# A change to a kernel

A Trainium2 kernel in raw Bass. Each change is traced through the code before it is run; then its result is given, and at the end why.

## The inputs

From the reference program:

~~~python
D_MODEL = 2048
BATCH = 1
SEQ = 256
DEPTH = 1
D_POOL = D_MODEL // 2
POOL_WINDOWS = (2, 4, 8, 16)
POOL_GROUPS = len(POOL_WINDOWS)
POOL_GW = D_POOL // POOL_GROUPS
D_HGRN = D_MODEL // 2
HGRN_HEAD_DIM = 128
HGRN_HEADS = D_HGRN // HGRN_HEAD_DIM
CHUNK = 64
D_IN = D_POOL + 4 * D_HGRN + 2 * D_MODEL
D_FF = ((8 * D_MODEL // 3 + 127) // 128) * 128
CONV_WIDTH = 3
PLE_DIM = 256
EPS = 1e-6
kernel_name = "hybrid_pool_hgrn2_gated_block"
_drawn_inputs = setup_inputs
def setup_inputs(seed: int = 0) -> dict:
    key = jax.random.key(seed)
    ks = jax.random.split(key, 24)
    f32 = jnp.float32
    def nrm(k, shape, scale):
        return jax.random.normal(k, shape, f32) * scale
    L = DEPTH
    return {
        "x": nrm(ks[0], (BATCH, SEQ, D_MODEL), 1.0),
        "p": nrm(ks[1], (DEPTH, BATCH, SEQ, PLE_DIM), 1.0),
        "ln_mix_w": 1.0 + nrm(ks[2], (L, D_MODEL), 0.02),
        "w_in": nrm(ks[3], (L, D_MODEL, D_IN), D_MODEL ** -0.5),
        "pool_mix_w": nrm(ks[4], (L, POOL_GROUPS, POOL_GW, POOL_GW), POOL_GW ** -0.5),
        "pool_scale": 1.0 + nrm(ks[5], (L, D_POOL), 0.02),
        "hgrn_lb_logits": nrm(ks[6], (DEPTH + 1, D_HGRN), 0.1),
        "hgrn_norm_w": 1.0 + nrm(ks[7], (L, D_HGRN), 0.02),
        "w_branch_a": nrm(ks[8], (L, D_POOL, D_MODEL), D_POOL ** -0.5),
        "w_branch_b": nrm(ks[9], (L, D_HGRN, D_MODEL), D_HGRN ** -0.5),
        "w_out": nrm(ks[10], (L, D_MODEL, D_MODEL), D_MODEL ** -0.5),
        "ln_ffn_w": 1.0 + nrm(ks[11], (L, D_MODEL), 0.02),
        "w_up": nrm(ks[12], (L, D_MODEL, 2 * D_FF), D_MODEL ** -0.5),
        "conv_w": nrm(ks[13], (L, CONV_WIDTH, 2 * D_FF), CONV_WIDTH ** -0.5),
        "conv_b": nrm(ks[14], (L, 2 * D_FF), 0.01),
        "w_down": nrm(ks[15], (L, D_FF, D_MODEL), D_FF ** -0.5),
        "ln_ple_w": 1.0 + nrm(ks[16], (L, D_MODEL), 0.02),
        "w_ple_gate": nrm(ks[17], (L, D_MODEL, D_MODEL), D_MODEL ** -0.5),
        "w_ple": nrm(ks[18], (L, PLE_DIM, D_MODEL), PLE_DIM ** -0.5),
        "ln_final_w": 1.0 + nrm(ks[19], (D_MODEL,), 0.02),
    }
def setup_inputs(seed=0):
    import zlib
    import numpy as np
    out = dict(_drawn_inputs(seed))
    spreads = {}
    factors = {'ln_mix_w': 3.473,
     'pool_scale': 59.1,
     'hgrn_norm_w': 78.232,
     'ln_ffn_w': 14.316,
     'conv_b': 27.988,
     'ln_ple_w': 200.0,
     'ln_final_w': 24.504,
     'w_ple_gate': 22.832,
     'p': 8.0,
     'w_ple': 8.0}
    for name, (base, spread) in spreads.items():
        noise = np.random.default_rng([zlib.crc32(name.encode()), seed]).standard_normal(out[name].shape)
        drawn = base * np.exp(spread * noise) if base else spread * noise
        out[name] = __import__('jax').numpy.asarray(drawn.astype(out[name].dtype))
    for name, factor in factors.items():
        out[name] = (out[name] * factor).astype(out[name].dtype)
    return out
~~~

## The kernel

This version passes the check below. Parts that the changes do not touch are left out, as marked.

~~~python
from contextlib import ExitStack
import concourse.bass as bass
import numpy as np
from concourse import mybir
ALU = mybir.AluOpType
ACT = mybir.ActivationFunctionType
AX_X = mybir.AxisListType.X
F32 = mybir.dt.float32
F32R = mybir.dt.float32r
I32 = mybir.dt.int32
P = 128
SEQ = 256
TB = SEQ // P
D = 2048
KD = D // P
# ... lines 16 to 20 left out
CHUNK = 64
D_IN = D_POOL + 4 * D_HGRN + 2 * D
D_FF = ((8 * D // 3 + 127) // 128) * 128
KF = D_FF // P
PLE = 256
EPS = 1e-6
NCOL = 512
NQ = D // NCOL
FW = NCOL // 2
# ... lines 30 to 32 left out
RING = 4
# ... lines 34 to 36 left out
UD = (KF + 1) // 2
NUP = (D_FF + FW - 1) // FW
MIX = 10 * UK
WOUT = MIX + NQ * 2 * (UK + UB)
UP = WOUT + NQ * UK
DOWN = UP + NUP * UK
GATE = DOWN + NQ * UD
# ... lines 44 to 46 left out
C_UP = C_WOUT + NQ
C_DOWN = C_UP + NUP
# ... lines 49 to 61 left out
def out_slot(n):
    return WOUT + UK * (n + 1)
# ... lines 64 to 70 stand in the diff
    return gate_slot(n) + 1
def chunk_end(c):
# ... lines 73 to 78 left out
    if c < C_DOWN:
        return up_slot(c - C_UP)
# ... lines 81 to 87 stand in the diff
SQ_AT = 6
MS_AT = SQ_AT + 4
STORE0 = MS_AT + 3
AUX_USES = sorted(
# ... lines 92 to 96 left out
    + [(OBT[g], f"obT{g}") for g in range(2)]
    + [(END[8 + g] + 1 + MIX_LAG * k, f"{('uT', 'mix')[k]}{g}") for g in range(2) for k in range(2)]
# ... lines 99 to 105 stand in the diff
for _slot, _name in AUX_USES:
    AUX_AT.setdefault(_slot, []).append(_name)
assert len(AUX) == len(AUX_USES)
VECS = [("ln_mix", KD), ("ln_ffn", KD), ("ln_ple", KD), ("pool_scale", 8), ("hgrn_norm", 8), ("lb", 16)]
VCOL = {}
_n = 0
for _name, _rows in VECS:
    VCOL[_name] = _n
# ... lines 114 to 119 stand in the diff
FILL = 312
def plus(base, per, it):
    return base if it is None else it * per + base
def build(nc, x, x_t, p_t, vecs, convs, w_in, pool_mix_w, w_branch_a, w_branch_b, w_out, w_up, w_down,
          w_ple_gate, w_ple, ln_final_w, ident_c, levels_c, counts_c, out):
    with ExitStack() as ctx:
        def sem(name):
            return ctx.enter_context(nc.semaphore(name))
        def sb(name, shape, dt=F32, where=ctx):
            return where.enter_context(nc.sbuf_tensor(name, shape, dt))
        ident = sb("ident", [P, P])
# ... lines 131 to 143 left out
        x_tok = sb("x_tok", [P, TB, D])
        xT = sb("xT", [P, KD, 2, SEQ], F32R)
        xT_hi, xT_lo = xT[:, :, 0, :], xT[:, :, 1, :]
        raw = sb("raw", [P, RING, 2, NCOL])
        w_hi = sb("w_hi", [P, RING, 2, NCOL], F32R)
        w_lo = sb("w_lo", [P, RING, 2, NCOL], F32R)
# ... lines 150 to 186 left out
        ffn = ExitStack()
        aT_hi = sb("aT_hi", [P, KF, SEQ], F32R, ffn)
        aT_lo = sb("aT_lo", [P, KF, SEQ], F32R, ffn)
        up_tmp = ExitStack()
        z = sb("z", [P, 4, SEQ], F32, up_tmp)
        cv = sb("cv", [P, 4, SEQ], F32, up_tmp)
        act_sig = sb("act_sig", [P, 2, SEQ], F32, up_tmp)
# ... lines 194 to 206 stand in the diff
        raw_full = [sem(f"raw_full{r}") for r in range(RING)]
        hi_full = sem("hi_full")
        lo_full = sem("lo_full")
        units_done = sem("units_done")
        aux_ready = sem("aux_ready")
        x_in = [sem(f"x_in{i}") for i in range(UK)]
        raw_half = [sem(f"raw_half{r}") for r in range(RING)]
        junk_set, first_hi, hi_half, lo_half = map(sem, ("junk_set", "first_hi", "hi_half", "lo_half"))
        sq_part, sum_part = sem("sq_part"), sem("sum_part")
        const_in, vec_in, conv_in, tok_in, late_in, p_in, lnf_in, out_done = map(
            sem, ("const_in", "vec_in", "conv_in", "tok_in", "late_in", "p_in", "lnf_in", "out_done"))
        lb_ready, scan_keep_set, half_set = map(sem, ("lb_ready", "scan_keep_set", "half_set"))
        xT_hi_ready, xT_ready = map(sem, ("xT_hi_ready", "xT_ready"))
# ... lines 220 to 228 left out
        obT_hi_ready, obT_ready = map(sem, ("obT_hi_ready", "obT_ready"))
        pad_set, uT_ready, sums_ready, means_ready, dT_ready, yaT_hi_ready, yaT_ready = map(
            sem, ("pad_set", "uT_ready", "sums_ready", "means_ready", "dT_ready", "yaT_hi_ready", "yaT_ready"))
        gates_ready, gated, m_ready, mT_hi_ready, mT_ready = map(
            sem, ("gates_ready", "gated", "m_ready", "mT_hi_ready", "mT_ready"))
        x_new, sq_ready, ms_sum, ms_ready, root_ready, rstd_ready = map(
            sem, ("x_new", "sq_ready", "ms_sum", "ms_ready", "root_ready", "rstd_ready"))
        z_half, z_read, z_ready, conv0, conv1, conv2, sig_u, prod_u, act_ready, aT_hi_ready, aT_ready = map(
# ... lines 237 to 242 stand in the diff
        newton = sem("newton")
        def row_tiles(w):
            return w[0].rearrange("(k p) n -> p k n", p=P)
        w_in_v, w_a_v, w_b_v, w_out_v = map(row_tiles, (w_in, w_branch_a, w_branch_b, w_out))
        w_up_v, w_down_v, w_pg_v, w_ple_v = map(row_tiles, (w_up, w_down, w_ple_gate, w_ple))
        def aux_flat(name):
            return aux[:, AUX[name] % 2, :]
        def aux_blocks(name, n=4):
            return aux[:, AUX[name] % 2, 0:n * SEQ].rearrange("p (b t) -> p b t", t=SEQ)
        def aux_arrived(eng, name, it=None):
            eng.wait_ge(aux_ready, plus(AUX[name] + 1, 2, it))
        def chunk_done(eng, c, it=None):
# ... lines 255 to 260 stand in the diff
            banks = aux[:].rearrange("p a (b n) -> p (a b) n", n=NCOL) if j % 2 else main[:].rearrange("p a b n -> p (a b) n")
            return banks[:, b, :]
        def width_of(u, it):
            return 2 * LAST_FW if it is None and UP <= u < UP + UK else NCOL
        def cols(n):
            return slice(n * NCOL, (n + 1) * NCOL)
        def in_time(tb):
            return slice(2 * P - 1, P - 1, -1) if tb else slice(0, P)
# ... lines 269 to 282 left out
        @block.sync
        def _(sp):
# ... lines 285 to 290 stand in the diff
                sp.dma_start(raw[:, u % RING, 0:n, :], w[:, k:k + n, col:col + NCOL]).then_inc(raw_full[u % RING], 32)
            def up_unit(u, k, col, width, it=None):
                def src(c):
                    at = slice(c, c + width) if it is None else bass.ds(it * (2 * FW) + c, width)
                    return w_up_v[:, k:k + 2, at]
                slot_split(u, it)
                sp.dma_start(raw[:, u % RING, :, 0:width], src(col)).then_inc(raw_full[u % RING], 16)
                sp.dma_start(raw[:, u % RING, :, width:2 * width], src(D_FF + col)).then_inc(raw_full[u % RING], 16)
# ... lines 299 to 330 left out
            for n in range(NQ):
                for i in range(UK):
                    rows(u, w_out_v, 2 * i, n * NCOL)
# ... lines 334 to 338 left out
            with sp.Fori(0, UP_PAIRS) as it:
                for j in (2, 3):
# ... lines 341 to 359 stand in the diff
            out_v = out[0].rearrange("(b p) n -> p b n", p=P)
            def send(tb, at):
                sp.dma_start(out_v[:, tb, at], x_tok[:, tb, at]).then_inc(out_done, 16)
            sp.wait_ge(y_high, 2)
            send(0, slice(2 * NCOL, D))
            sp.wait_ge(y_low, 1)
            send(0, slice(0, 2 * NCOL))
            sp.wait_ge(y_high, 3)
# ... lines 368 to 376 left out
        def _(pe):
            def main_released(c):
                if c < 8:
                    g, k = c // 4, c % 4
                    pe.wait_ge((tok_ready, tok_ready, v_ready, g_ready)[k], (4 * g + 2, 4 * g + 4, 2 * g + 2, 2 * g + 2)[k])
                elif c < C_MIX:
                    pe.wait_ge(tok_ready, 8 + 2 * (c - 7))
                elif c < C_WOUT:
                    n, k = (c - C_MIX) // 4, (c - C_MIX) % 4
                    pe.wait_ge(gates_ready if k < 2 else gated, 4 * n + 2 * (k % 2 + 1))
                elif c < C_UP:
                    pe.wait_ge(x_new, 2 * (c - C_WOUT + 1))
# ... lines 389 to 395 stand in the diff
                kind, g = name.rstrip("0123456789."), name.split(".")[0][-1:]
# ... lines 397 to 399 left out
                elif kind == "qT":
                    pe.wait_ge(qT_ready, g + 1)
                elif kind == "fT":
# ... lines 403 to 411 left out
                elif kind == "obT":
                    pe.wait_ge(obT_ready, 4 * (g + 1))
                elif kind == "uT":
                    pe.wait_ge(uT_ready, g + 1)
                elif kind == "mix":
                    pe.wait_ge(yaT_ready, 4 * (g + 1))
                elif kind == "mT":
# ... lines 419 to 426 stand in the diff
                if AUX[name] >= 2:
                    aux_released(AUX_USES[AUX[name] - 2][1])
            def row_tile(u, c, i, n, hi, lo, k, a, tb, width=NCOL, tiles=2):
                acc = main_acc(c, tb, width)
                th = hi[:, k + a, tb * P:(tb + 1) * P]
                tl = lo[:, k + a, tb * P:(tb + 1) * P]
                wh = w_hi[:, u % RING, a, 0:width]
                wl = w_lo[:, u % RING, a, 0:width]
                first, end = i == 0 and a == 0, i == n - 1 and a == tiles - 1
# ... lines 436 to 438 left out
            def unit(u, c, i, n, hi, lo, k, it=None, width=NCOL, tiles=2):
                pe.wait_ge(lo_full, plus(u + 1, 2 * UK, it))
                for a in range(tiles):
                    for tb in range(TB):
                        mm = row_tile(u, c, i, n, hi, lo, k, a, tb, width, tiles)
                mm.then_inc(units_done, 1)
            def first_row_tile():
                wh, wl = w_hi[:, 0, 0, :], w_lo[:, 0, 0, :]
                th, tl = ([t[:, 0, tb * P:(tb + 1) * P] for tb in range(TB)] for t in (xT_hi, xT_lo))
# ... lines 448 to 457 left out
            def first_unit():
                first_row_tile()
                pe.wait_ge(xT_ready, 2)
                pe.wait_ge(lo_full, 1)
                for tb in range(TB):
                    mm = row_tile(0, 0, 0, UK, xT_hi, xT_lo, 0, 1, tb)
                mm.then_inc(units_done, 1)
            def chunk_unit(u, c, i, n, hi, lo, k, **more):
                if i == 0 and c >= 2:
                    main_released(c - 2)
# ... lines 468 to 473 stand in the diff
                    pe.wait_ge(z_read, plus(j, 2, it))
                if i == 0 and j == 0:
                    pe.wait_ge(x_new, 2 * (NQ - 1))
                def long_rows():
                    for a in range(2):
                        k = 2 * i + a
                        for b in range(blocks):
                            mm = pe.matmul(up_acc(j, b), w_hi[:, u % RING, a, b * P:(b + 1) * P],
                                           xT[:, k, :, :].rearrange("p h t -> p (h t)"), start=(k == 0), stop=(k == KD - 1))
                    return mm
                def short_rows():
                    for a in range(2):
                        k = 2 * i + a
                        for b in range(blocks):
                            mm = pe.matmul(up_acc(j, b)[:, 0:SEQ], w_lo[:, u % RING, a, b * P:(b + 1) * P], xT[:, k, 0, :],
                                           start=False, stop=False)
                    return mm
                if i % 2:
                    short_rows()
                    mm = long_rows()
                else:
                    long_rows()
                    mm = short_rows()
# ... lines 497 to 507 left out
            def transposes(name, src, n=4):
                dst = aux_blocks(name)
                for b in range(n):
                    for tb in range(TB):
                        at = in_time(tb) if name[:2] in ("mT", "uT") else slice(tb * P, (tb + 1) * P)
                        mm = pe.transpose(dst[:, b, at], src(b, tb), ident[:])
                mm.then_inc(aux_ready, 1)
            def x_block(n):
                return lambda b, tb: x_tok[:, tb, n * NCOL + b * P:n * NCOL + (b + 1) * P]
# ... lines 517 to 559 left out
            def side(name):
# ... lines 561 to 580 left out
                elif name[:3] == "mix":
                    pool_mix(int(name[3]))
                elif name == "ms":
                    token_sums()
                elif name[:2] == "mT":
                    pe.wait_ge(m_ready, int(name[2]) + 1)
                    transposes(name, tok_block(m_tok))
# ... lines 588 to 597 stand in the diff
                for _ in range(n):
                    pe.matmul(main[:, 0, 0, 0:P], junk[:, 0:P], junk[:, 0:P], start=True, stop=True)
# ... lines 600 to 604 left out
            for c in range(C_MIX):
                for i in range(c == 0, UK):
                    if c == 0:
# ... lines 608 to 613 left out
                        for tb in range(TB):
                            mm = row_tile(u, c, i, UK, xT_hi, xT_lo, 2 * i, 1, tb)
# ... lines 616 to 633 left out
            for i in range(UK):
                if i % 2 == 0:
                    pe.wait_ge(xT_ready, 4 * (NQ + i // 2 + 1))
# ... lines 637 to 641 left out
            with pe.Fori(0, UP_PAIRS) as it:
                for j in (2, 3):
# ... lines 644 to 655 stand in the diff
                    if n == 0 and i % 2 == 0:
                        pe.wait_ge(xT_ready, 4 * (2 * NQ + i // 2 + 1))
                    chunk_unit(u, c, i, UK, xT_hi, xT_lo, 2 * i)
# ... lines 659 to 661 left out
                if n < NQ - 1:
                    chunk_unit(u, c + 1, 0, 1, pT_hi, pT_lo, 0)
                    u += 1
            c = C_GATE + 2 * (NQ - 1)
            for tb in range(TB):
                for j in range(SPLIT_TB):
                    pe.wait_ge(lo_full, u + j + 1)
                    for a in range(2):
                        i = UK - SPLIT_TB + j
                        mm = row_tile(u + j, c, i, UK, xT_hi, xT_lo, 2 * i, a, tb)
# ... lines 672 to 675 left out
                if tb == 0:
                    for a in range(2):
                        mm = row_tile(u + SPLIT_TB, c + 1, 0, 1, pT_hi, pT_lo, 0, a, tb)
                    mm.then_inc(ple_done, 1)
                    continue
                for b in range(2):
                    if b:
                        pe.wait_ge(emb_ready, 2 * (NQ - 1) + 1)
                    acc = last_ple(b)
                    for a in range(2):
                        wh, wl = (w[:, (u + SPLIT_TB) % RING, a, b * FW:(b + 1) * FW] for w in (w_hi, w_lo))
                        th, tl = (t[:, a, tb * P:(tb + 1) * P] for t in (pT_hi, pT_lo))
                        pe.matmul(acc, th, wh, start=a == 0, stop=False)
                        pe.matmul(acc, th, wl, start=False, stop=False)
                        mm = pe.matmul(acc, tl, wh, start=False, stop=a == 1)
                    mm.then_inc(ple_done, 1)
        @block.scalar
        def _(ac):
            def split_hi(u, it=None):
                if u >= UNITS:
                    return
                ac.wait_ge(raw_full[u % RING], plus(32 * (u // RING + 1), 32 * (2 * UK // RING), it))
# ... lines 698 to 703 stand in the diff
                ac.wait_ge(rstd_ready, norm + 1)
                for tb in range(TB):
                    ac.activation(dst(tb), main_acc(c, tb), func, scale=rstd[:, norm, tb:tb + 1]).then_inc(done, 1)
            def x_hi(i):
                ac.wait_ge(x_in[i], 16)
# ... lines 709 to 717 stand in the diff
                if u >= RING:
                    ac.wait_ge(units_done, u - RING + 1)
                ac.activation(w_hi[:, u % RING, 0, :], raw[:, u % RING, 0, :], ACT.Copy).then_inc(hi_half, 1)
                ac.wait_ge(raw_full[u % RING], 32 * (u // RING + 1))
                ac.activation(w_hi[:, u % RING, 1, :], raw[:, u % RING, 1, :], ACT.Copy).then_inc(hi_full, 1)
            def square_rows(q):
                ac.wait_ge(xT_ready, 4 * (q + 1))
# ... lines 725 to 795 left out
            def up_post(j, i, it=None):
# ... lines 797 to 801 left out
                if i == 1:
                    ac.wait_ge(z_ready, plus(j + 1, 2, it))
                    for b in range(2 * nf):
                        f = up_tile(j) + b % nf + KF * (b // nf)
# ... lines 806 to 811 left out
                if i == 6:
# ... lines 813 to 824 stand in the diff
                if s == 9:
# ... lines 826 to 913 left out
            end_scale(1, cols(0))
            end_scale(1, cols(1))
        @block.vector
        def _(dve):
            def split_lo(u, it=None):
                if u >= UNITS:
# ... lines 920 to 925 stand in the diff
                dve.wait_ge(hi_half, u)
                dve.tensor_tensor(w_lo[:, u % RING, 0, :], raw[:, u % RING, 0, :], w_hi[:, u % RING, 0, :].bitcast(F32),
                                  ALU.subtract).then_inc(lo_half, 1)
                dve.wait_ge(hi_full, u + 1)
                dve.tensor_tensor(w_lo[:, u % RING, 1, :], raw[:, u % RING, 1, :], w_hi[:, u % RING, 1, :].bitcast(F32),
                                  ALU.subtract).then_inc(lo_full, 1)
            def sum_rows(q):
# ... lines 933 to 935 left out
                dve.tensor_tensor(x_raw[:, 0:4, :], x_raw[:, 0:4, :], x_raw[:, 4 * q:4 * q + 4, :], ALU.add).then_inc(sum_part, 1)
                if q == 3:
                    for n in (2, 1):
                        dve.wait_ge(sum_part, 5 - n)
                        dve.tensor_tensor(x_raw[:, 0:n, :], x_raw[:, 0:n, :], x_raw[:, n:2 * n, :], ALU.add).then_inc(sum_part, 1)
            def x_lo(i):
                for k in (2 * i, 2 * i + 1):
                    dve.wait_ge(xT_hi_ready, k + 1)
# ... lines 944 to 952 stand in the diff
            def step(ins):
# ... lines 954 to 956 left out
            def rsqrt(ms, first, tmp, dst, done):
                step(dve.tensor_tensor(tmp, first, first, ALU.mult))
                step(dve.scalar_tensor_tensor(out=tmp, in0=tmp, scalar=-0.5, in1=ms, op0=ALU.mult, op1=ALU.mult))
                dve.scalar_tensor_tensor(out=dst, in0=tmp, scalar=1.5, in1=first, op0=ALU.add, op1=ALU.mult).then_inc(done, 1)
# ... lines 961 to 1095 left out
            def up_post(j, i, it=None):
                nf = 2 if j else 1
                f0 = lambda f: slice(f, f + 1) if it is None else bass.ds(it * 4 + f, 1)
                if i == 0:
                    dve.wait_ge(z_half, plus(j + 1, 2, it))
                    zs, acc = z[:, 0:2 * nf, :], up_acc(j, slice(0, 2 * nf))
# ... lines 1102 to 1105 left out
                if i == 2:
                    dve.wait_ge(conv0, plus(j + 1, 2, it))
                    for tap, done in ((1, conv1), (0, conv2)):
# ... lines 1109 to 1114 left out
                        last_op.then_inc(done, 1)
# ... lines 1116 to 1120 left out
                    dve.tensor_tensor(act[:, 0:nf, :], act[:, 0:nf, :], act_sig[:, 0:nf, :], ALU.mult).then_inc(act_ready, 1)
                if i == 6:
# ... lines 1123 to 1134 stand in the diff
                    dve.wait_ge(vec_in, 16)
                    lbc = VCOL["lb"]
                    dve.tensor_tensor(lbT[:, 1, :], vecT[:, lbc:lbc + 8], vecT[:, lbc + 8:lbc + 16], ALU.subtract).then_inc(lb_ready, 1)
                if s == 10:
                    dve.wait_ge(lb_ready, 2)
                    dve.tensor_scalar(lbT[:, 1, :], lbT[:, 0, :], -1.0, 1.0, ALU.mult, ALU.add).then_inc(lb_ready, 1)
# ... lines 1141 to 1163 left out
                for n in range(NQ):
# ... lines 1165 to 1170 left out
                    if s == merge_slot(n, 3):
# ... lines 1172 to 1174 left out
                        dve.tensor_tensor(m_tok[:], sig_a[:], sig_b[:], ALU.add).then_inc(m_ready, 1)
                    if s == merge_slot(n, 3) + 2:
                        dve.wait_ge(mT_hi_ready, n + 1)
                        dve.tensor_tensor(mT_lo[:, 4 * n:4 * n + 4, :], aux_blocks(f"mT{n}"),
                                          mT_hi[:, 4 * n:4 * n + 4, :].bitcast(F32), ALU.subtract).then_inc(mT_ready, 1)
                    for norm, c, at, name, vec in ((1, C_WOUT + n, out_slot(n), f"x1T{n}", "ln_ffn"),
                                                   (2, C_DOWN + n, down_slot(n), f"x2T{n}", "ln_ple")):
                        if s == at:
# ... lines 1183 to 1190 stand in the diff
                                inverse_rms(norm)
                        if s == at + 2:
                            lo_blocks(name, xT_lo, xT_hi, 4 * n, VCOL[vec] + 4 * n, xT_hi_ready, xT_ready, 4 * (NQ * norm + n))
                    if s == ple_slot(n) and n < NQ - 1:
                        chunk_done(dve, C_GATE + 2 * n + 1)
                        for tb in range(TB):
                            dve.wait_ge(sig_ready, 2 * n + tb + 1)
                            dve.tensor_tensor(sig_g[:, tb, :], main_acc(C_GATE + 2 * n + 1, tb), sig_g[:, tb, :], ALU.mult).then_inc(emb_ready, 1)
# ... lines 1199 to 1283 left out
        def _(pool):
# ... lines 1285 to 1297 left out
            for g in range(2):
# ... lines 1299 to 1314 left out
                        pool.tensor_tensor(e[:, :, 1, :], e[:, :, 1, :], halves(qT_flat, P)[:, :, 1, :], ALU.mult).then_inc(qk_ready, 1)
                pool.wait_ge(o_ms, g + 1)
# ... lines 1317 to 1322 stand in the diff
            root(1)
# ... lines 1324 to 1329 stand in the diff
                power(st[:, 1, tb:tb + 1], st[:, 0, tb:tb + 1], end_root)
_INS = ["w_in", "pool_mix_w", "w_branch_a", "w_branch_b", "w_out", "w_up", "w_down", "w_ple_gate", "w_ple", "ln_final_w"]
def laid_out(inputs):
    v = {n: np.asarray(inputs[n]) for n in ("x", "p", "ln_mix_w", "ln_ffn_w", "ln_ple_w", "pool_scale", "hgrn_norm_w",
                                            "hgrn_lb_logits", "conv_w", "conv_b")}
    rows = [v[n].reshape(-1, P) for n in ("ln_mix_w", "ln_ffn_w", "ln_ple_w", "pool_scale", "hgrn_norm_w", "hgrn_lb_logits")]
    conv = np.concatenate([v["conv_w"][0], v["conv_b"]], 0).reshape(4, 2 * KF, P)
# ... lines 1337 to 1347 left out
    return (np.eye(P, dtype=np.float32), np.stack(masks, 1).astype(np.float32),
            np.broadcast_to(np.asarray(counts, np.float32), (P, 4, PAD)))
# ... lines 1350 to 1363 left out
~~~

## The check

Each version is built for the chip and then run in the instruction-level simulator with its race detector on. The run must end, and the outputs must be finite and agree with the reference within bounds. A version can fail by a data race, a semaphore race, a deadlock, NaN or inf, wrong values, a read of memory that it has not written, or a refusal by the build. The simulator fills memory that was never written with NaN and refuses most reads of bytes that still belong to an earlier tile.

## Change 1, to the kernel above

~~~diff
--- before.py
+++ after.py
@@ -64,7 +64,13 @@
 def up_slot(j):
     return UP + UK * (j + 1)
 def down_slot(n):
-    return DOWN + UD * (n + 1)
+    return DOWN + 2 * UD * (n // 2) + 2 * UD - 1 + n % 2
+def down_unit(p, i, a=0):
+    return DOWN + 2 * UD * p + 2 * i + a
+SEVEN_AT = ((5, 8, 11, 14, 17), (5, 8, 11, 14, 17))
+SEVENS = [down_unit(p, i) for p in range(2) for i in SEVEN_AT[p]]
+SEVEN = {u: q for q, u in enumerate(SEVENS)}
+N_SEVEN = [len(SEVEN_AT[0]), len(SEVENS)]
 def gate_slot(n):
     return GATE + (UK + 1) * n + UK
 def ple_slot(n):
@@ -81,7 +87,7 @@
     if c < C_GATE:
         return down_slot(c - C_DOWN)
     return (gate_slot, ple_slot)[(c - C_GATE) % 2]((c - C_GATE) // 2)
-P_T = DOWN + 14
+P_T = GATE + 4
 X_TOK_AT = [20, 24, 28, 32]
 MIX_LAG = 7
 PAD = max(WINDOWS)
@@ -99,7 +105,6 @@
     + [(merge_slot(n, 3) + 1, f"mT{n}") for n in range(NQ)]
     + [(out_slot(n) + 1, f"x1T{n}") for n in range(NQ)]
     + [(UP + 5, "rB")]
-    + [(down_slot(n) + 1, f"x2T{n}") for n in range(NQ)]
 )
 AUX = {name: a for a, (_, name) in enumerate(AUX_USES)}
 AUX_AT = {}
@@ -114,6 +119,8 @@
     _n += _rows
 NVEC = _n
 UP_PAIRS = (NUP - 2) // 2
+X2_AT = {down_slot(n) + 1: n for n in range(NQ)}
+COMBINE_AT = [down_slot(2 * p) - 4 for p in range(2)]
 SPLIT_TB = 3
 def up_tile(j):
     return max(2 * j - 1, 0)
@@ -194,13 +201,19 @@
         act = sb("act", [P, 2, SEQ], F32, up_tmp)
         rB = sb("rB", [P, SEQ], F32, up_tmp)
         up_tmp.close()
-        p_raw = sb("p_raw", [P, 2, SEQ], F32, ffn)
-        pT_hi = sb("pT_hi", [P, 2, SEQ], F32R, ffn)
-        pT_lo = sb("pT_lo", [P, 2, SEQ], F32R, ffn)
+        w_sums = sb("w_sums", [P, 4, NCOL], F32, ffn)
+        a_sums = sb("a_sums", [P, 2, SEQ], F32, ffn)
+        a_sums_hi = sb("a_sums_hi", [P, 4, P], F32R, ffn)
+        a_sums_lo = sb("a_sums_lo", [P, 4, P], F32R, ffn)
         ffn.close()
+        w_sums_hi, w_sums_lo = (xT[:, KD // 2 + 4 * k:KD // 2 + 4 * (k + 1), :, :].rearrange("p k h t -> p (k h t)")
+                                .rearrange("p (a n) -> p a n", n=NCOL) for k in range(2))
         last = ExitStack()
         lnf = sb("lnf", [P, D], F32, last)
         sig_g = sb("sig_g", [P, TB, NCOL], F32, last)
+        p_raw = sb("p_raw", [P, 2, SEQ], F32, last)
+        pT_hi = sb("pT_hi", [P, 2, SEQ], F32R, last)
+        pT_lo = sb("pT_lo", [P, 2, SEQ], F32R, last)
         last.close()
         main = ctx.enter_context(nc.psum_tensor("main", [P, 2, TB, NCOL], F32))
         aux = ctx.enter_context(nc.psum_tensor("aux", [P, 2, 2 * NCOL], F32))
@@ -237,6 +250,11 @@
             sem, ("z_half", "z_read", "z_ready", "conv0", "conv1", "conv2", "sig_u", "prod_u", "act_ready", "aT_hi_ready", "aT_ready"))
         pT_hi_ready, pT_ready, sig_ready, emb_ready, y_pre = map(
             sem, ("pT_hi_ready", "pT_ready", "sig_ready", "emb_ready", "y_pre"))
+        w_summed, w_sums_hi_ready, w_sums_ready, w_sums_done = map(
+            sem, ("w_summed", "w_sums_hi_ready", "w_sums_ready", "w_sums_done"))
+        a_sum_part, a_summed, a_sums_hi_ready, a_sums_ready = map(
+            sem, ("a_sum_part", "a_summed", "a_sums_hi_ready", "a_sums_ready"))
+        x2_turned, copied, combined = map(sem, ("x2_turned", "copied", "combined"))
         gate_done, ple_done, end_sq, base_sum, base_ready, end_ms, end_root, end_rstd = map(
             sem, ("gate_done", "ple_done", "end_sq", "base_sum", "base_ready", "end_ms", "end_root", "end_rstd"))
         y_low, y_high = sem("y_low"), sem("y_high")
@@ -255,6 +273,13 @@
             eng.wait_ge(units_done, plus(chunk_end(c), 2 * UK, it))
         def main_acc(c, tb, width=NCOL):
             return main[:, c % 2, tb, 0:width]
+        def down_acc(n, tb):
+            return main[:, n, tb, :] if n < 2 else aux[:, n - 2, tb * NCOL:(tb + 1) * NCOL]
+        def product(p, k):
+            return main[:, k // 2, k % 2, :] if p else aux[:, k // 2, (k % 2) * NCOL:(k % 2 + 1) * NCOL]
+        def x2_blocks(n):
+            flat = main[:, n, :, :].rearrange("p b n -> p (b n)") if n < 2 else aux[:, n - 2, :]
+            return flat.rearrange("p (b t) -> p b t", t=SEQ)
         def last_ple(b):
             return main[:, (C_GATE + 1) % 2, 1 - b, 0:FW]
         def up_acc(j, b=slice(0, 4)):
@@ -285,6 +310,8 @@
             def slot_split(u, it=None):
                 if u >= RING:
                     sp.wait_ge(lo_full, plus(u - RING + 1, 2 * UK, it))
+                if u - RING in SEVEN and it is None:
+                    sp.wait_ge(w_summed, 3 * (SEVEN[u - RING] + 1))
             def rows(u, w, k, col):
                 slot_split(u)
                 n = min(2, w.shape[1] - k)
@@ -341,19 +368,18 @@
                     for i in range(UK):
                         up_unit(UP + j * UK + i, 2 * i, up_tile(j) * P, FW, it)
             u = DOWN
-            for n in range(NQ):
+            for p in range(2):
                 for i in range(UD):
-                    rows(u, w_down_v, 2 * i, n * NCOL)
-                    u += 1
-                    if n == 0 and i == 10:
-                        sp.wait_ge(aT_ready, NUP)
-                        sp.dma_start(p_raw[:], p_t).then_inc(p_in, 16)
+                    for a in range(2):
+                        rows(u, w_down_v, 2 * i, (2 * p + a) * NCOL)
+                        u += 1
             for n in range(NQ):
                 for i in range(UK):
                     rows(u, w_pg_v, 2 * i, n * NCOL)
                     u += 1
                     if n == 0 and i == 5:
                         sp.wait_ge(units_done, GATE)
+                        sp.dma_start(p_raw[:], p_t).then_inc(p_in, 16)
                         sp.dma_start(lnf[:], ln_final_w.rearrange("(a n) -> a n", a=1).to_broadcast([P, D])).then_inc(lnf_in, 16)
                 rows(u, w_ple_v, 0, n * NCOL)
                 u += 1
@@ -389,7 +415,7 @@
                 elif c < C_DOWN:
                     pe.wait_ge(z_read, c - C_UP + 2)
                 elif c < C_GATE:
-                    pe.wait_ge(x_new, 2 * (NQ + c - C_DOWN + 1))
+                    pe.wait_ge(combined, 13)
                 else:
                     pe.wait_ge((sig_ready, emb_ready)[(c - C_GATE) % 2], 2 * ((c - C_GATE) // 2 + 1))
             def aux_released(name):
@@ -419,8 +445,6 @@
                     pe.wait_ge(mT_ready, g + 1)
                 elif name[:3] == "x1T":
                     pe.wait_ge(xT_ready, 4 * (NQ + g + 1))
-                elif name[:3] == "x2T":
-                    pe.wait_ge(xT_ready, 4 * (2 * NQ + g + 1))
                 elif kind == "rB":
                     pe.wait_ge(z_read, 1)
             def aux_begin(name):
@@ -468,6 +492,61 @@
                 unit(u, c, i, n, hi, lo, k, **more)
                 for name in AUX_AT.get(u, ()):
                     side(name)
+                if u in X2_AT:
+                    turn_x2(X2_AT[u])
+            def triple(acc, th, tl, wh, wl, start, stop):
+                pe.matmul(acc, th, wh, start=start, stop=False)
+                pe.matmul(acc, th, wl, start=False, stop=False)
+                return pe.matmul(acc, tl, wh, start=False, stop=stop)
+            def act_block(k, tb):
+                return aT_hi[:, k, tb * P:(tb + 1) * P], aT_lo[:, k, tb * P:(tb + 1) * P]
+            def act_sum(k):
+                return a_sums_hi[:, k, :], a_sums_lo[:, k, :]
+            def ring_tile(u, t):
+                return w_hi[:, u % RING, t, :], w_lo[:, u % RING, t, :]
+            def sum_tile(t):
+                return w_sums_hi[:, t, :], w_sums_lo[:, t, :]
+            def down_plain(u, p, i, a):
+                pe.wait_ge(lo_full, u + 1)
+                tiles = min(2, KF - 2 * i)
+                for t in range(tiles):
+                    for tb in range(TB):
+                        mm = triple(down_acc(2 * p + a, tb), *act_block(2 * i + t, tb), *ring_tile(u, t),
+                                    start=i == 0 and t == 0, stop=2 * i + t == KF - 1)
+                mm.then_inc(units_done, 1)
+            def down_seven(u, p, i, a):
+                q = SEVEN[u - a]
+                first, end = i == SEVEN_AT[p][0], i == SEVEN_AT[p][-1]
+                pe.wait_ge(lo_full, u + 1)
+                if a == 0:
+                    if first:
+                        if p:
+                            pe.wait_ge(xT_ready, 4 * (2 * NQ + 2))
+                        else:
+                            pe.wait_ge(z_read, NUP + 1)
+                    triple(product(p, 0), *act_block(2 * i, 0), *ring_tile(u, 0), start=first, stop=end)
+                    mm = triple(down_acc(2 * p, 0), *act_block(2 * i + 1, 0), *ring_tile(u, 1), start=False, stop=False)
+                else:
+                    pe.wait_ge(a_sums_ready, q + 1)
+                    mm = triple(down_acc(2 * p + 1, 0), *act_sum(2), *ring_tile(u, 1), start=False, stop=False)
+                mm.then_inc(units_done, 1)
+            def down_sums(u, p, i, half):
+                q = SEVEN[u]
+                first, end = i == SEVEN_AT[p][0], i == SEVEN_AT[p][-1]
+                pe.wait_ge(w_sums_ready, 2 * q + half + 1)
+                if half == 0:
+                    triple(product(p, 1), *act_sum(3), *sum_tile(0), start=first, stop=end)
+                    mm = triple(product(p, 3), *act_sum(1), *sum_tile(1), start=first, stop=end)
+                else:
+                    triple(product(p, 2), *act_sum(0), *sum_tile(2), start=first, stop=end)
+                    mm = triple(down_acc(2 * p, 1), *act_block(2 * i + 1, 1), *sum_tile(3), start=False, stop=False)
+                mm.then_inc(w_sums_done, 1)
+            def turn_x2(n):
+                pe.wait_ge(x_new, 2 * (NQ + n + 1))
+                for b in range(4):
+                    for tb in range(TB):
+                        mm = pe.transpose(x2_blocks(n)[:, b, tb * P:(tb + 1) * P], x_block(n)(b, tb), ident[:])
+                mm.then_inc(x2_turned, 1)
             def up_rows(j, u, i, it=None, blocks=4):
                 pe.wait_ge(lo_full, plus(u + 1, 2 * UK, it))
                 if i == 0 and j:
@@ -588,10 +667,6 @@
                 elif name[:3] == "x1T":
                     pe.wait_ge(x_new, 2 * (int(name[3]) + 1))
                     transposes(name, x_block(int(name[3])))
-                elif name[:3] == "x2T":
-                    pe.wait_ge(z_read, NUP + 1)
-                    pe.wait_ge(x_new, 2 * (NQ + int(name[3]) + 1))
-                    transposes(name, x_block(int(name[3])))
                 else:
                     rstd_rows()
             def warm_up(n):
@@ -644,12 +719,24 @@
                     for i in range(UK):
                         up_rows(j, UP + j * UK + i, i, it)
             u = DOWN
-            for n in range(NQ):
+            for p in range(2):
+                if p:
+                    pe.wait_ge(combined, 5)
+                else:
+                    main_released(C_DOWN - 2)
                 for i in range(UD):
-                    if n == 0:
+                    if p == 0:
                         pe.wait_ge(aT_ready, min(i + 2, NUP))
-                    chunk_unit(u, C_DOWN + n, i, UD, aT_hi, aT_lo, 2 * i, tiles=min(2, KF - 2 * i))
-                    u += 1
+                    for a in range(2):
+                        if i in SEVEN_AT[p]:
+                            down_seven(u, p, i, a)
+                        else:
+                            down_plain(u, p, i, a)
+                        if u - 2 - a in SEVEN:
+                            down_sums(u - 2 - a, p, i - 1, a)
+                        if u in X2_AT:
+                            turn_x2(X2_AT[u])
+                        u += 1
             for n in range(NQ):
                 c = C_GATE + 2 * n
                 for i in range(UK if n < NQ - 1 else UK - SPLIT_TB):
@@ -698,6 +785,9 @@
                 if u >= RING:
                     ac.wait_ge(units_done, plus(u - RING + 1, 2 * UK, it))
                 w = width_of(u, it)
+                if it is None and u - 1 in SEVEN:
+                    ac.activation(w_hi[:, u % RING, 1, :], raw[:, u % RING, 1, :], ACT.Copy).then_inc(hi_full, 1)
+                    return
                 ac.activation(w_hi[:, u % RING, :, 0:w], raw[:, u % RING, :, 0:w], ACT.Copy).then_inc(hi_full, 1)
             def store(c, dst, norm, done, func=ACT.Copy):
                 chunk_done(ac, c)
@@ -709,9 +799,14 @@
                 for k in (2 * i, 2 * i + 1):
                     ac.activation(xT_hi[:, k, :], x_raw[:, k, :], ACT.Copy, scale=ln_mix[:, k:k + 1]).then_inc(xT_hi_ready, 1)
             def hi_blocks(name, dst, first, vec, done):
-                aux_arrived(ac, name)
+                if name[:3] == "x2T":
+                    ac.wait_ge(x2_turned, int(name[3]) + 1)
+                    src = x2_blocks(int(name[3]))
+                else:
+                    aux_arrived(ac, name)
+                    src = aux_blocks(name)
                 for b in range(4):
-                    ac.activation(dst[:, first + b, :], aux_blocks(name)[:, b, :], ACT.Copy,
+                    ac.activation(dst[:, first + b, :], src[:, b, :], ACT.Copy,
                                   scale=vecT[:, vec + b:vec + b + 1]).then_inc(done, 1)
             def half_hi(u):
                 ac.wait_ge(raw_half[u % RING], 16 * (u // RING + 1))
@@ -813,12 +908,36 @@
                     ac.wait_ge(act_ready, plus(j + 1, 2, it))
                     k = slice(up_tile(j), up_tile(j) + nf) if it is None else bass.ds(it * 4 + up_tile(j), nf)
                     ac.activation(aT_hi[:, k, :], act[:, 0:nf, :], ACT.Copy).then_inc(aT_hi_ready, 1)
+            def sums_hi(q, part):
+                if part == 0:
+                    ac.wait_ge(a_summed, q + 1)
+                    if q:
+                        ac.wait_ge(w_sums_done, 2 * q)
+                    ac.activation(a_sums_hi[:].rearrange("p k t -> p (k t)"), a_sums[:].rearrange("p k t -> p (k t)"),
+                                  ACT.Copy).then_inc(a_sums_hi_ready, 1)
+                else:
+                    half = part - 1
+                    ac.wait_ge(w_summed, 3 * q + (1, 3)[half])
+                    if q:
+                        ac.wait_ge(w_sums_done, 2 * (q - 1) + half + 1)
+                    ac.activation(w_sums_hi[:, 2 * half:2 * half + 2, :], w_sums[:, 2 * half:2 * half + 2, :],
+                                  ACT.Copy).then_inc(w_sums_hi_ready, 1)
             def slot(s):
                 if s < UK - LEAD:
                     half_hi(s + LEAD)
                     x_hi(s + LEAD)
                 else:
                     split_hi(s + LEAD)
+                if s + 1 in SEVEN:
+                    sums_hi(SEVEN[s + 1], 0)
+                    sums_hi(SEVEN[s + 1], 1)
+                if s in SEVEN:
+                    sums_hi(SEVEN[s], 2)
+                for p in range(2):
+                    if s == COMBINE_AT[p]:
+                        ac.wait_ge(w_sums_done, 2 * N_SEVEN[p])
+                        ac.wait_ge(w_sums_ready, 2 * N_SEVEN[p])
+                        ac.activation(w_sums[:, 0, :], product(p, 0), ACT.Copy).then_inc(copied, 1)
                 if s == 0:
                     ac.dma_start(vecT[:], vecs).then_inc(vec_in, 16)
                     ac.dma_start(ident[:], ident_c).then_inc(const_in, 16)
@@ -920,6 +1039,10 @@
                     return
                 dve.wait_ge(hi_full, plus(u + 1, 2 * UK, it))
                 w = width_of(u, it)
+                if it is None and u - 1 in SEVEN:
+                    dve.tensor_tensor(w_lo[:, u % RING, 1, :], raw[:, u % RING, 1, :], w_hi[:, u % RING, 1, :].bitcast(F32),
+                                      ALU.subtract).then_inc(lo_full, 1)
+                    return
                 dve.tensor_tensor(w_lo[:, u % RING, :, 0:w], raw[:, u % RING, :, 0:w], w_hi[:, u % RING, :, 0:w].bitcast(F32),
                                   ALU.subtract).then_inc(lo_full, 1)
             def half_lo(u):
@@ -944,9 +1067,10 @@
                     dve.scalar_tensor_tensor(out=xT_lo[:, k, :], in0=x_raw[:, k, :], scalar=ln_mix[:, k:k + 1],
                                              in1=xT_hi[:, k, :].bitcast(F32), op0=ALU.mult, op1=ALU.subtract).then_inc(xT_ready, 1)
             def lo_blocks(name, lo, hi, first, vec, hi_done, done, count):
+                src = x2_blocks(int(name[3])) if name[:3] == "x2T" else aux_blocks(name)
                 for b in range(4):
                     dve.wait_ge(hi_done, count + 2 * (b // 2) + 2)
-                    dve.scalar_tensor_tensor(out=lo[:, first + b, :], in0=aux_blocks(name)[:, b, :],
+                    dve.scalar_tensor_tensor(out=lo[:, first + b, :], in0=src[:, b, :],
                                              scalar=vecT[:, vec + b:vec + b + 1], in1=hi[:, first + b, :].bitcast(F32),
                                              op0=ALU.mult, op1=ALU.subtract).then_inc(done, 1)
             steps = [0]
@@ -1123,12 +1247,64 @@
                     dve.wait_ge(aT_hi_ready, plus(j + 1, 2, it))
                     k = slice(up_tile(j), up_tile(j) + nf) if it is None else bass.ds(it * 4 + up_tile(j), nf)
                     dve.tensor_tensor(aT_lo[:, k, :], act[:, 0:nf, :], aT_hi[:, k, :].bitcast(F32), ALU.subtract).then_inc(aT_ready, 1)
+            def weight_sums(u):
+                q, a, b = SEVEN[u], u % RING, u % RING + 1
+                dve.tensor_tensor(w_sums[:, 0:2, :], raw[:, b, 0:2, :], raw[:, a:b + 1, 0, :], ALU.subtract).then_inc(w_summed, 1)
+                dve.wait_ge(w_summed, 3 * q + 1)
+                dve.tensor_tensor(w_sums[:, 2, :], raw[:, b, 1, :], w_sums[:, 0, :], ALU.subtract).then_inc(w_summed, 1)
+                dve.wait_ge(w_summed, 3 * q + 2)
+                dve.tensor_tensor(w_sums[:, 3, :], raw[:, a, 1, :], w_sums[:, 2, :], ALU.subtract).then_inc(w_summed, 1)
+            def sums_lo(q, part):
+                if part == 0:
+                    dve.wait_ge(a_sums_hi_ready, q + 1)
+                    dve.tensor_tensor(a_sums_lo[:].rearrange("p k t -> p (k t)"), a_sums[:].rearrange("p k t -> p (k t)"),
+                                      a_sums_hi[:].rearrange("p k t -> p (k t)").bitcast(F32), ALU.subtract).then_inc(a_sums_ready, 1)
+                else:
+                    half = slice(2 * (part - 1), 2 * part)
+                    dve.wait_ge(w_sums_hi_ready, 2 * q + part)
+                    dve.tensor_tensor(w_sums_lo[:, half, :], w_sums[:, half, :], w_sums_hi[:, half, :].bitcast(F32),
+                                      ALU.subtract).then_inc(w_sums_ready, 1)
+            combines = [0]
+            def combine(p, part):
+                c0, c1 = cols(2 * p), cols(2 * p + 1)
+                p1, p5, p6, p7 = (product(p, k) for k in range(4))
+                t = [w_sums[:, k, :] for k in range(4)]
+                def add(out, a, b):
+                    combines[0] += 1
+                    return dve.tensor_tensor(out, a, b, ALU.add).then_inc(combined, 1)
+                if part == 0:
+                    dve.wait_ge(w_sums_done, 2 * N_SEVEN[p])
+                    add(x_tok[:, 0, c0], p1, x_tok[:, 0, c0])
+                    dve.wait_ge(copied, p + 1)
+                    add(t[0], p6, t[0])
+                if part == 1:
+                    dve.wait_ge(combined, combines[0])
+                    add(t[1], p5, t[0])
+                    add(t[2], p7, t[0])
+                if part == 2:
+                    dve.wait_ge(combined, combines[0])
+                    add(t[3], p5, t[2])
+                    add(x_tok[:, 0, c1], x_tok[:, 0, c1], t[1])
+                if part == 3:
+                    dve.wait_ge(combined, combines[0])
+                    add(x_tok[:, 1, c0], x_tok[:, 1, c0], t[2])
+                    add(x_tok[:, 1, c1], x_tok[:, 1, c1], t[3])
             def slot(s):
                 if s < UK - LEAD:
                     half_lo(s + LEAD)
                     x_lo(s + LEAD)
                 else:
                     split_lo(s + LEAD)
+                if s + 2 in SEVEN:
+                    weight_sums(s + 2)
+                if s + 1 in SEVEN:
+                    sums_lo(SEVEN[s + 1], 0)
+                for k in range(2):
+                    if s - k in SEVEN:
+                        sums_lo(SEVEN[s - k], k + 1)
+                for p in range(2):
+                    if COMBINE_AT[p] <= s < COMBINE_AT[p] + 4:
+                        combine(p, s - COMBINE_AT[p])
                 if SQ_AT < s < SQ_AT + 4:
                     sum_rows(s - SQ_AT)
                 if s == 7:
@@ -1183,8 +1359,11 @@
                             chunk_done(dve, c)
                             if norm == 1 and n == 0:
                                 dve.wait_ge(tok_in, 16 * NQ)
+                            if norm == 2:
+                                dve.wait_ge(combined, combines[0])
                             for tb in range(TB):
-                                dve.tensor_tensor(x_tok[:, tb, cols(n)], main_acc(c, tb), x_tok[:, tb, cols(n)], ALU.add).then_inc(x_new, 1)
+                                acc = main_acc(c, tb) if norm == 1 else down_acc(n, tb)
+                                dve.tensor_tensor(x_tok[:, tb, cols(n)], acc, x_tok[:, tb, cols(n)], ALU.add).then_inc(x_new, 1)
                         if s == at + 1 and n == NQ - 1:
                             mean_square(norm)
                             if norm == 2:
@@ -1317,6 +1496,25 @@
                 power(nrm[:, 1, :], nrm[:, 0, :], o_root)
                 pool.wait_ge(g_ready, 2 * (g + 1))
                 pool.tensor_tensor(dec[:, 0, :], dec[:, 0, :], g_tok[:].rearrange("p b n -> p (b n)"), ALU.mult).then_inc(o_gated, 1)
+            def act_sums(u, q):
+                k = u - DOWN - 2 * UD * (u >= DOWN + 2 * UD)
+                if q == 0:
+                    pool.wait_ge(aT_ready, NUP)
+                else:
+                    pool.wait_ge(a_sums_ready, q)
+                a = a_sums[:].rearrange("p k (b t) -> p k b t", t=P)
+                a11, a12, a21, a22 = a[:, 0, 0], a[:, 1, 0], a[:, 0, 1], a[:, 1, 1]
+                done = 4 * q
+                pool.tensor_tensor(a_sums[:], aT_hi[:, k:k + 2, :].bitcast(F32), aT_lo[:, k:k + 2, :].bitcast(F32),
+                                   ALU.add).then_inc(a_sum_part, 1)
+                pool.wait_ge(a_sum_part, done + 1)
+                pool.tensor_tensor(a22, a21, a22, ALU.add).then_inc(a_sum_part, 1)
+                pool.wait_ge(a_sum_part, done + 2)
+                pool.tensor_tensor(a21, a11, a21, ALU.subtract).then_inc(a_sum_part, 1)
+                pool.wait_ge(a_sum_part, done + 3)
+                pool.tensor_tensor(a11, a22, a11, ALU.subtract).then_inc(a_sum_part, 1)
+                pool.wait_ge(a_sum_part, done + 4)
+                pool.tensor_tensor(a12, a12, a11, ALU.subtract).then_inc(a_summed, 1)
             def product(j, nf, it=None):
                 pool.wait_ge(conv2, plus(j + 1, 1, it))
                 pool.tensor_tensor(act[:, 0:nf, :], cv[:, 0:nf, :], cv[:, nf:2 * nf, :], ALU.mult).then_inc(prod_u, 1)
@@ -1324,6 +1522,8 @@
             product(0, 1)
             with pool.Fori(0, NUP - 1) as it:
                 product(1, 2, it)
+            for q, u in enumerate(SEVENS):
+                act_sums(u, q)
             root(2)
             for tb in range(TB):
                 pool.wait_ge(end_ms, tb + 1)
~~~

### Trace

1. Hunks in diff order.
 - Slots: `down_slot` interleaves two chunks per pass p. `SEVENS` names the pair units that use seven products.
 - P_T moves to GATE+4, and the x2T entries leave AUX_USES. `X2_AT` and `COMBINE_AT` are added.
 - SBUF: w_sums, a_sums, a_sums_hi and a_sums_lo over the up_tmp space; w_sums_hi/lo inside xT blocks 8-15; p_raw and pT in `last`.
 - New semaphores. PSUM views `down_acc`, `product`, `x2_blocks` over main and aux.
 - SP: `w_summed` wait, new weight order, later p_raw load.
 - PE: `combined` waits, the down_* functions, `turn_x2`.
 - ACT: `sums_hi`, tile-1-only split, the `copied` copy.
 - DVE: `weight_sums`, `sums_lo`, `combine`, new x_new operands.
 - Pool: `act_sums`.

2. Numbers. KF=43, UD=22, NUP=22. With UK=8 and UB=4 (their lines are left out), UP=208, DOWN=384, GATE=472. SEVENS = 394, 400, 406, 412, 418, 438, 444, 450, 456, 462, each with u%4 of 2 or 0, so `b = u % RING + 1` stays within 3. down_slot gives 427, 428, 471, 472, which are the counts after the last unit of each chunk. These agree with the PE loop.

3. Is the algebra right? `raw[:, b, 0:2] - raw[:, a:b+1, 0]` gives T1=B12-B11 and T3=B22-B12; then T2=B22-T1 and tile 3 = B21-T2. Pool leaves a22=S1=A21+A22, a21=S3=A11-A21, a11=S2=S1-A11, a12=S4=A12-S2. The flat order is S2, S3, S4, S1. PE forms P1, A12·B21 into C11, P5=S1·T1, P7=S3·T3, P6=S2·T2, S4·B22 into C12, and A22·(B21-T2) into C21. `combine` makes U2=p1+p6, t1=U2+p5, t2=U2+p7, t3=t2+p5. That is Winograd's form with every sign right. The values hold.

4. Does any unit need unsplit weights? The second unit of a pair splits only tile 1, and `down_seven` with a=1 reads `ring_tile(u, 1)` alone. The last i=21 has one tile, and `tiles` is 1.

5. May raw be overwritten under `weight_sums`? SP for u+4 waits `w_summed >= 3*(q+1)`, and u+5 follows it on the same queue. Is raw of u+1 there when DVE reads it at slot u-2? `split_lo(s + LEAD)` has waited hi_full; with LEAD=3 that covers u+1. LEAD's line is left out, so nothing rests on this.

6. Is w_sums safe over z and cv? DVE first writes it at slot 392. The up_post steps end with DVE waiting on aT_hi_ready before its aT_lo, so the ACT and Pool reads are past. Pool waits `aT_ready >= 22`. From one pair to the next, slot u_q-2 is u_(q-1)+4, after `sums_lo` part 2 at u_(q-1)+1 has waited w_sums_hi_ready. Space grows from 13 KiB to 14 KiB above aT.

7. xT blocks 8-15: PE's up reads end before ACT's write at slot 393, since `split_hi` has waited on units_done above 384. x2T0 and x2T1 use blocks 0-7 only, and x2T2/3 follow the last sums. a_sums_hi is guarded by `w_sums_done >= 2*q`, a_sums by `a_sums_ready >= q`. Pool's in-place steps each wait on a_sum_part, four per q.

8. PSUM owners. Pass 0 accumulates in main after z_read 22; its products take aux after `z_read >= NUP + 1`. Pass 1 accumulates in aux after `combined >= 5`. The fifth add is `add(t[3], p5, t[2])`, the last read of aux. x2T0/1 go into main after x_new 10 and 12; pass 1's products wait xT_ready 40. The gate chunks wait combined 13 = 8+5. All four hand-overs count out.

9. Progress: unit u+1 needs a_sums_ready from DVE slot u-1, and half 1 of the sums, issued after unit u+3, needs DVE slot u+1. Neither engine is asked for later work first. At slot 423 `combine` needs sums issued after unit 421. No cycle appears.

10. pT now follows p_raw in `last`. After unit GATE+4, PE has waited xT_ready 44, which frees aux[0] only. The code that fills pT is left out, so this stays open and carries no weight.

11. Do ACT and DVE meet in one bank in the combine? At slot 423 ACT waits w_sums_done 10 and w_sums_ready 10, then runs `ac.activation(w_sums[:, 0, :], product(p, 0), ACT.Copy).then_inc(copied, 1)`. That reads all of aux bank 0. DVE at the same slot waits only w_sums_done 10 and runs `add(x_tok[:, 0, c0], p1, x_tok[:, 0, c0])`, reading the same bank on all 128 partitions. `dve.wait_ge(copied, p + 1)` stands after that add, so it protects t0 and not the first read.

12. Could an earlier wait order the pair? hi_full for slot 423's `split_hi` precedes the ACT copy on ACT's queue, so it says nothing about the copy's end. w_sums_ready 10 comes from slot 419 and precedes DVE's add. Neither direction is closed. Slot 467 repeats this on main[0,0]. DVE's `split_lo` usually gives ACT a head start, but that is timing, not order.

13. Does a pair of reads count? The Trainium skill's PSUM page says ScalarE and VectorE in one bank and quadrant together raise a collision, reads against reads included. The printed `lo_blocks` waits `hi_done, count + 2 * (b // 2) + 2`, so DVE reads a bank only after ACT has finished both its blocks; that is the separation missing here.

14. Ranking: the only unclosed conflict in the printed lines is ACT's copy of product 0 against DVE's add from it, first at slot 423. Values, counts and hand-overs otherwise hold. The likely result is a PSUM bank conflict report; the remaining doubt is whether unordered reads alone are flagged.

Verdict before the run: it fails with a data race (chance of passing: 40 in 100).

### Result

The version failed with a data race.

~~~text
PsumBankConflict: PSUM bank conflict (core 0): DVE READ(aux) and the earlier Activation READ(aux) both use PSUM bank 4, partitions 0-31, and nothing orders them: the earlier instruction is Activation instruction #745 and engine DVE is only synchronized with Activation instructions through #744.
Prior Instruction I-7730 : ACT Activation wait:S[w_sums_ready]>=10 out=[dt.float32@w_sums_set:[[2048, 128], [1, 512]]] in=[dt.float32@aux_set:[[2048, 128], [1, 512]], 0, 1, 0] func=ActivationFunctionType.Copy  update:S[copied]++1
Current Instruction I-9456 : DVE TensorTensor wait:S[w_sums_done]>=10 out=[dt.float32@x_tok_set:[[4096, 128], [1, 512]]] in=[dt.float32@aux_set:[[2048, 128], [1, 512]], dt.float32@x_tok_set:[[4096, 128], [1, 512]]] op=AluOpType.add  update:S[combined]++1
~~~

## Trying a fix

Step 11 found this fault: instruction I-7730 is ACT's `copied` copy out of `aux`, I-9456 is DVE's first add, and bank 4 is `product(0, 0)`. The add waits only for `w_sums_done` 10. Waiting for `copied` before it orders both passes, including the repeat on `main`.

~~~diff
--- before.py
+++ after.py
@@ -1275,6 +1275,6 @@
                 if part == 0:
                     dve.wait_ge(w_sums_done, 2 * N_SEVEN[p])
+                    dve.wait_ge(copied, p + 1)
                     add(x_tok[:, 0, c0], p1, x_tok[:, 0, c0])
-                    dve.wait_ge(copied, p + 1)
                     add(t[0], p6, t[0])
                 if part == 1:
~~~

The increment of `copied` comes with the completion of ACT's copy, so DVE's first read of the bank now follows ACT's read in both passes. Every count stays as it was, and no space is added. ACT's copy needs `w_sums_ready` from DVE slots before the combine, so the moved wait closes no cycle. What remains is a later fault that the first one hid, most likely around `x2T2`, `x2T3` and the left-out `P_T` code. Chance of passing: 77 in 100.

The patched version passed the check.

The check passes, so no second fault lay behind the first, as the forecast had feared; the patched version was not run on a chip. The patch cures the fault and keeps the seven products whole. It gives up the overlap of ACT's copy with DVE's first add. The one moved wait serves slots 423 and 467, and the printed code shows no other place to mend.

## Why change 1 failed

The rule that decides the case is stated by the message and by the Trainium skill's PSUM page: two engines in one bank and quadrant at the same time collide even when both only read, so something must order them.

Before the change these lines were safe because DVE alone read a finished down chunk. Where ACT and DVE shared a bank in `lo_blocks`, a wait on `hi_done` separated them.

A chip would be harmed whenever the two reads overlap: the page reports `PSUM_COLLISION`, status 1004 and wrong read data. How often they overlap was not measured.

The trace in hindsight. The verdict was right. Step 11 decided it, with steps 12 and 13, and the run confirms the missing order of step 12.

Step 6 is false in "slot u_q-2 is u_(q-1)+4": from 418 to 438 it is 436 = 418 + 18; the +4 holds within a pass.

Recounts of SEVENS, slots 423 and 467, `xT_ready` 40 and 44, and `combined` 5 and 13 agree with the code.

Step 5 names LEAD=3, whose line is left out, and step 2 takes UK and UB from left-out lines. Step 10's doubt about pT is closed only for the simulator, by the patched version's pass. That pass also covers slot 467, since the same `combine` serves both passes.

To carry over. When a change makes two of TensorE, ScalarE and VectorE access the same PSUM bank and quadrant, reads included, check that the accesses themselves are ordered, in either direction. The wait must stand before the later engine's first access to the bank, not only before its use of a copied value.
